# A change to a kernel

A Trainium2 kernel in Tile. Each change is traced through the code before it is run; then its result is given, and at the end why.

## The inputs

From the reference program:

~~~python
D_MODEL = 1024
BATCH = 1
SEQ = 128
DEPTH = 4
DEC_BATCH = 1
DEC_SEQ = 256
PAST_LEN = 128
GRID_W = 64
N_MIXERS = 4
HEAD_DIM = 64
ROPE_THETA = 10000.0
Q_BLOCK = 128
WINDOW = 128
EPS = 1e-6
NEG_INF = -1e30
A_HEADS = D_MODEL // (2 * HEAD_DIM)
A_VDIM = 2 * HEAD_DIM
GQA_HEADS = D_MODEL // HEAD_DIM
GQA_KV_HEADS = GQA_HEADS // 4
GQA_GROUP = GQA_HEADS // GQA_KV_HEADS
D_KDIM = 128
D_HEADS = D_MODEL // D_KDIM
D_VDIM = D_MODEL // D_HEADS
D_FDIM = D_HEADS * D_KDIM
CHUNK = 64
D_FF = -(-8 * D_MODEL // (3 * 256)) * 256
N_LAYERS_A = (DEPTH + 3) // 4
N_LAYERS_B = (DEPTH + 2) // 4
N_LAYERS_C = (DEPTH + 1) // 4
N_LAYERS_D = DEPTH // 4
kernel_name = 'hybrid_diffusion_prefix_trunk_step'
~~~

The reference program's inputs, by name, type and shape:

~~~text
x_prompt: float32 [1, 128, 1024]
x_sample: float32 [1, 256, 1024]
c: float32 [1, 1024]
cache_a_k: float32 [1, 1, 128, 16, 64]
cache_a_v: float32 [1, 1, 128, 8, 128]
cache_b_k: float32 [1, 1, 128, 4, 64]
cache_b_v: float32 [1, 1, 128, 4, 64]
cache_c_k: float32 [1, 1, 128, 4, 64]
cache_c_v: float32 [1, 1, 128, 4, 64]
state_d: float32 [1, 1, 2, 8, 128, 128]
c_ctx: float32 [1024]
norm_mix: float32 [4, 1024]
norm_ffn: float32 [4, 1024]
w_ada: float32 [4, 1024, 6144]
b_ada: float32 [4, 6144]
w_ffn_gate: float32 [4, 1024, 2816]
w_ffn_up: float32 [4, 1024, 2816]
w_ffn_down: float32 [4, 2816, 1024]
w_qkv_a: float32 [1, 1024, 3072]
w_o_a: float32 [1, 1024, 1024]
qn_a: float32 [1, 64]
kn_a: float32 [1, 64]
subln_a: float32 [1, 128]
lam_q1_a: float32 [1, 64]
lam_k1_a: float32 [1, 64]
lam_q2_a: float32 [1, 64]
lam_k2_a: float32 [1, 64]
w_qkv_b: float32 [1, 1024, 1536]
w_o_b: float32 [1, 1024, 1024]
qn_b: float32 [1, 64]
kn_b: float32 [1, 64]
sink_b: float32 [1, 16]
w_qkv_c: float32 [1, 1024, 1536]
w_o_c: float32 [1, 1024, 1024]
qn_c: float32 [1, 64]
kn_c: float32 [1, 64]
w_in_d: float32 [1, 1024, 5120]
w_o_d: float32 [1, 1024, 1024]
gn_d: float32 [1, 128]
lb_logits_d: float32 [2, 4, 1024]
~~~

## The kernel

This version passes the check below. Parts that the changes do not touch are left out, as marked.

~~~python
from contextlib import ExitStack, contextmanager, nullcontext
import numpy as np
import concourse.bass as bass
import concourse.tile as tile
from concourse import mybir
from concourse._compat import with_exitstack
F32 = mybir.dt.float32
F32R = mybir.dt.float32r
BF16 = mybir.dt.bfloat16
AF = mybir.ActivationFunctionType
ALU = mybir.AluOpType
AX = mybir.AxisListType
PSUM = bass.MemoryType.PSUM
D = 1024
KC = 8
TOK = 384
NP = 128
DFF = 2816
HALF = 11
EPS = 1e-6
UC = 1024
NX = TOK + 2
LOOKM = (3,3,3,4)
LOOKW = (3,4,4)
LOOKF = (4,4,4,4)
RAW_BUFS = 4
W_BUFS = 5
ADA_BUFS = 3
ADA_GROUPS = (1, 0, 2, 4, 3, 5)
SCALE_PE = (0, 1, 2)
PACE = ((0, 1, 2, 3),) * 3
LIM0 = 42
WARM = 16
DMAQ = "aawaawaacw"
PSCH = (4,4,5,5,5,6,6,7,7,7,8,8,9,9,9,10,10)
ILN = (0,0,0,0,0,1,1,2)
POPS = 2
IL0 = (0,0,0,0,0,0,1,0)
ADA_PE = ((4, 0), (4, 1), (4, 3), (4, 4), (4, 5), (4, 7), (3, 0), (3, 1), (3, 3), (3, 4), (3, 5), (3, 7))
ADA_QKV = ((0, 0, 1, 0, 0, 0, 1, 0),) * 4
ADA_A = (((0.5,1),),((0.5,1),),((1.6,2),),(),((0.5,1),),((1.6,2),))
HOLD = 7
ADA_PRIO = -100
HCOL = (0, 1024, 2048, 4096)
SPLIT_PRIO = -100
ADL = 2
FIN = ((1, 1.4), (1, 3.05), (2, 1.15), (2, 1.25), (2, 1.4), (2, 1.6))
EV = (4, 6)
GA = (1, 3, 5, 7)
LIMF = 8
LATE = 3
RS = (0,1,2,4)
N7 = 4
PREP = 3
RK = (1.0, 1.1, 1.2, 1.3, 1.5, 2.5, 5.5)
DBANKS = dict(acc=(4, 5, 1, 2, 3), tr=(7, 0, 6))
RMS_AT = 1
ATT_A = (2, 3, 1, 1, 2, 1, 0)
ATT_B = (3, 4, 2, 1, 1, 3, 0)
LN_EXP = "natural_log_exp_and_others"
SILU = "silu_and_others"
SIGM = "sigmoid_and_others"
def wo_first(li):
    return 5 if li == 3 else 4
def wo_order(li):
    n = wo_first(li)
    if li < 3:
        return [(k, d) for k in range(KC) for d in range(n)] + [(k, d) for d in range(n, 8) for k in range(KC)]
    last = KC - 1
    order = [(k, d) for k in range(last) for d in range(n)] + [(k, n) for k in range(last)]
    return order + [(last, d) for d in range(n + 1)] + [(k, d) for d in range(n + 1, 8) for k in range(KC)]
def hgrn_order():
    n = 8 - LATE
    seq = [(h, i) for h in range(n) for i in range(4)]
    return seq + [(h, i) for h in range(n, 8) for i in range(3)] + [(h, 3) for h in range(n, 8)]
def down_order():
    last = HALF - 1
    order = [(k, d) for d in (0, 1) for k in range(last)] + [(last, 0), (last, 1)]
    return order + [(k, d) for d in range(2, 8) for k in range(HALF)]
def slice_cols(li):
    if li == 0:
        return [0, 1536, 512, 2560]
    if li == 3:
        return [3072, 3584]
    return [0, 1024, 512]
def block_list():
    out = []
    for li in range(4):
        if li == 0:
            out += [("in", 0, k, c0, 512) for k in range(KC) for c0 in (2048, 1024)]
        if li == 3:
            out += [("in", li, k, c0, 128) for k in range(KC) for c0 in HCOL]
        for c0 in slice_cols(li):
            for k in range(KC):
                out.append(("in", li, k, c0, 512))
        if li == 3:
            for h, i in hgrn_order()[4:]:
                for k in range(KC):
                    out.append(("in", li, k, HCOL[i] + h * 128, 128))
        for k, d in wo_order(li):
            out.append(("o", li, k, d * 128, 128))
        for half in range(2):
            f0 = half * HALF
            rest = f0
            if half == 0:
                rest = f0 + 4
                for f in (f0, f0 + 2):
                    for k in range(KC):
                        for j in (f, f + 1):
                            out.append(("gate", li, k, j * 128, 128))
                            out.append(("up", li, k, j * 128, 128))
            for f in range(rest, f0 + HALF):
                for m in ("gate", "up"):
                    for k in range(KC):
                        out.append((m, li, k, f * 128, 128))
            for k, d in down_order():
                out.append(("down", li, f0 + k, d * 128, 128))
    return out
def ada_list():
    out = []
    for c in range(8):
        out += [(0, 0, c, True), (0, 1, c, c in SCALE_PE)]
    out += [(0, g, c, (g, c) in ADA_PE) for g in ADA_GROUPS[2:] for c in range(8)]
    return out + [(li, g, c, False) for li in (1, 2, 3) for g in ADA_GROUPS for c in range(8)]
@with_exitstack
def trunk(ctx: ExitStack, tc: tile.TileContext, a):
    nc = tc.nc
    V, S, G, T = nc.vector, nc.scalar, nc.gpsimd, nc.tensor
    const = ctx.enter_context(tc.tile_pool(name="const", bufs=1))
    big = ctx.enter_context(tc.tile_pool(name="big", bufs=1))
    wp = ctx.enter_context(tc.tile_pool(name="wp", bufs=W_BUFS))
    wk = ctx.enter_context(tc.tile_pool(name="wk", bufs=5))
    sm = ctx.enter_context(tc.tile_pool(name="sm", bufs=4))
    ada_ctx = ctx.enter_context(ExitStack())
    adap = ada_ctx.enter_context(tc.tile_pool(name="adap", bufs=1))
    pp = ctx.enter_context(tc.tile_pool(name="pp", bufs=1, space=PSUM))
# ... lines 137 to 149 left out
    def bank(kind="acc"):
# ... lines 151 to 153 left out
    def tbank():
        return bank("tr")
# ... lines 156 to 174 left out
    n_units = sum(b[4] for b in blocks) // UC
    st = dict(dma=0, split=0, blk=0, col=0, raw={}, hi={}, lo={}, look=3)
    def w_dma():
# ... lines 178 to 181 left out
        t = wp.tile([128, UC], F32, name="raw", tag="raw", bufs=RAW_BUFS)
# ... lines 183 to 191 left out
        S.copy(out=hi, in_=st["raw"][u])
# ... lines 193 to 219 left out
    def mod_tile(li):
        if li not in mods:
            mods[li] = sm.tile([128, 48, 2], F32, name="mod", tag="mod", bufs=2)
        return mods[li]
    dram = ctx.enter_context(tc.tile_pool(name="dram", bufs=1, space=bass.MemoryType.DRAM))
# ... lines 225 to 230 left out
        ad.update(pool=pool, cond=t, junk=pool.tile([128, UC], BF16, name="junk3"), load=192)
        while ada_dma():
            pass
    def ada_dma():
# ... lines 235 to 242 left out
        else:
            ad["held"] += 1
            t = ad["pool"].tile([128, D], F32, name="ada", tag="ada", bufs=ADA_BUFS)
# ... lines 246 to 248 left out
    def ada_finish(li, g):
        m = mod_of(li, g)
        V.tensor_tensor(out=m, in0=m, in1=bada[:, li, g * 8:g * 8 + 8].unsqueeze(2).to_broadcast([128, 8, 2]),
                        op=ALU.add)
        if g in (1, 4):
            V.scalar_tensor_tensor(out=m, in0=m, scalar=1.0,
                                   in1=norms[:, li, g // 4, :].unsqueeze(2).to_broadcast([128, 8, 2]),
                                   op0=ALU.add, op1=ALU.mult)
    def ada_parts():
# ... lines 258 to 268 left out
        def reduce(j):
            V.tensor_tensor_reduce(out=ad["junk"], in0=raw, in1=ad["cond"][:, j, :], op0=ALU.mult, op1=ALU.add,
# ... lines 271 to 273 left out
        def product():
            t = tbank()
            for k in range(KC):
                r = k % 4 * 32
                T.matmul(out=t[r:r + 32, 0:128], lhsT=condP[:, k, :], rhs=raw[:, k * 128:k * 128 + 128],
                         start=k < 4, stop=k >= 4)
            row = wk.tile([128, 128], F32, name="row", tag="row", bufs=1)
# ... lines 281 to 283 left out
        def turn(row):
            t = tbank()
            T.matmul(out=t[:, 0:2], lhsT=row, rhs=quarter, start=True, stop=True)
# ... lines 287 to 295 left out
    def ada_step(n=1):
        for _ in range(n):
# ... lines 298 to 301 left out
    def ada_until(li, g):
        end = max(i for i, e in enumerate(adas) if e[:2] == (li, g)) + 1
# ... lines 304 to 307 left out
    def rsqrt_parts(out, ss, scale, alloc):
# ... lines 309 to 312 left out
        def newton():
            V.tensor_scalar(out=v2, in0=ss, scalar1=-0.5 * scale, scalar2=-0.5 * EPS, op0=ALU.mult, op1=ALU.add)
            V.tensor_tensor(out=v2, in0=v2, in1=ln, op=ALU.mult)
            V.tensor_tensor(out=v2, in0=v2, in1=ln, op=ALU.mult)
            V.scalar_tensor_tensor(out=out, in0=v2, scalar=1.5, in1=ln, op0=ALU.add, op1=ALU.mult)
        return root, newton
    def rsqrt(out, ss, scale, shape, alloc):
        for part in rsqrt_parts(out, ss, scale, alloc):
            part()
    def mm3(out, lh, ll, rh, rl, start, stop):
        T.matmul(out=out, lhsT=lh, rhs=rh, start=start, stop=False)
        T.matmul(out=out, lhsT=lh, rhs=rl, start=False, stop=False)
        T.matmul(out=out, lhsT=ll, rhs=rh, start=False, stop=stop)
    nrm = {}
    def track(d):
        if d == 0:
            nrm["acc"] = wk.tile([128, TOK], F32, name="sqa", tag="sqa", bufs=1)
# ... lines 330 to 332 left out
        S.activation(out=sq, in_=x[:, d, :], func=AF.Square)
        V.tensor_tensor(out=nrm["acc"], in0=nrm["acc"], in1=sq, op=ALU.add)
    def x_update(d, ps, gate):
        for c0, c1, j in ((0, NP, 0), (NP, TOK, 1)):
            V.scalar_tensor_tensor(out=x[:, d, c0:c1], in0=ps[:, c0:c1], scalar=gate[:, d, j:j + 1],
                                   in1=x[:, d, c0:c1], op0=ALU.mult, op1=ALU.add)
    def pair(c, rows, lows):
# ... lines 340 to 343 left out
        row = rows[:, c % 2, :, :]
        n = 1 + (c in SCALE_PE)
        m = mod_tile(0)
        bank = [None]
# ... lines 348 to 351 left out
        def product():
            t = bank[0] = tbank()
            for g in range(n):
                for k in range(KC):
                    p = k % 4 * 32
                    T.matmul(out=t[p:p + 32, g * 128:g * 128 + 128], lhsT=condP[:, k, :],
                             rhs=raw[g][:, k * 128:k * 128 + 128], start=k < 4, stop=k >= 4)
            S.copy(out=row[:, 0:n, :], in_=t[:, 0:n * 128].rearrange("p (g n) -> p g n", g=n))
            if n == 1:
                for j in range(2):
                    V.tensor_tensor_reduce(out=junk, in0=raw[1], in1=condb[:, j, :], op0=ALU.mult, op1=ALU.add,
# ... lines 363 to 366 left out
        def turn():
            t = bank[0][:, 256:260]
            for g in range(n):
                T.matmul(out=t[:, 2 * g:2 * g + 2], lhsT=row[:, g, :], rhs=quarter, start=True, stop=True)
            V.tensor_copy(out=m[:, c:8 * n:8, :], in_=t[:, 0:2 * n].rearrange("p (g j) -> p g j", g=n))
            V.tensor_tensor(out=m[:, c:16:8, :], in0=m[:, c:16:8, :],
                            in1=bada[:, 0, c:16:8].unsqueeze(2).to_broadcast([128, 2, 2]), op=ALU.add)
            V.scalar_tensor_tensor(out=m[:, 8 + c, :], in0=m[:, 8 + c, :], scalar=1.0,
                                   in1=norms[:, 0, 0, c:c + 1].to_broadcast([128, 2]), op0=ALU.add, op1=ALU.mult)
        return product, turn
    def first_products(att, aside):
# ... lines 378 to 385 left out
        S.activation(out=condP[:, :, 0:2], in_=condT, func=AF.Silu)
        S.activation(out=crow, in_=crow, func=AF.Silu)
# ... lines 388 to 392 left out
        for _ in range(WARM):
            T.matmul(out=idle[:, 0:128], lhsT=ones, rhs=ones, start=True, stop=True)
        V.reduce_sum(out=quarter, in_=ident.rearrange("p (j i) -> p i j", i=32)[:, 0:2, :], axis=AX.X)
        ss = tbank()[:, :TOK]
        for c in range(KC):
            S.activation(out=sq[:, c, :], in_=x[:, c, :], func=AF.Square)
            if c % 2:
                V.tensor_tensor(out=sq[:, c, :], in0=sq[:, c - 1, :], in1=sq[:, c, :], op=ALU.add)
                T.matmul(out=ss, lhsT=ones, rhs=sq[:, c, :], start=c == 1, stop=c == KC - 1)
        r = wk.tile([128, TOK], F32, name="rn", tag="rn", bufs=1)
# ... lines 403 to 421 left out
        def products(k, i):
            wh, wl = take("in", 0, k, (2048, 1024)[i], 512, look=0 if k < KC - 1 else None)
            for p, (xs, ws) in enumerate(((hh, wh), (hh, wl), (hl, wh))):
                for t in range(3):
                    T.matmul(out=ps[3 * i + t], lhsT=xs[:, k, t * 128:t * 128 + 128], rhs=ws,
# ... lines 427 to 459 left out
    def modulated(c, r, sc, sh, hh, hl):
# ... lines 461 to 466 left out
        for c0, c1, j in ((0, NP, 0), (NP, TOK, 1)):
            ins = V.scalar_tensor_tensor(out=hl[:, c, c0:c1], in0=xr[:, c0:c1], scalar=sh[:, c, j:j + 1],
                                         in1=hh[:, c, c0:c1].bitcast(F32), op0=ALU.add, op1=ALU.subtract)
        if c == HOLD:
            hold["ada"] = ins.ins
    class Norm:
# ... lines 473 to 491 left out
        def rms(self):
            ss = tbank()[:, :TOK]
            T.matmul(out=ss, lhsT=ones, rhs=nrm["acc"], start=True, stop=True)
            self.r = wk.tile([128, TOK], F32, name="rn", tag="rn", bufs=1)
# ... lines 496 to 498 left out
        def scaled(self, ps):
            b = sm.tile([128, 2], F32, name="bx", tag="bx", bufs=8)
# ... lines 501 to 509 left out
    def proj_slices(li, hh, hl, cols, post, ids, step, pend=(), pops=1):
        pend = list(pend)
        for i, c0 in cols:
            ps = [bank_at(j) for j in ids[i]]
            for k in range(KC):
                step(i, k)
                for _ in range(pops):
# ... lines 517 to 519 left out
                for t in range(3):
                    c = slice(t * 128, t * 128 + 128)
                    T.matmul(out=ps[t], lhsT=hh[:, k, c], rhs=wh, start=k == 0, stop=False)
                    T.matmul(out=ps[t], lhsT=hh[:, k, c], rhs=wl, start=False, stop=False)
                for t in range(3):
                    c = slice(t * 128, t * 128 + 128)
                    T.matmul(out=ps[t], lhsT=hl[:, k, c], rhs=wh, start=False, stop=k == KC - 1)
# ... lines 527 to 531 left out
    def early(li, nd, ps, weights, hh, hl, step=0):
        todo = list(range(KC))
        for k in range(KC):
            for f, (wh, wl) in enumerate(weights(k)):
# ... lines 536 to 538 left out
            if k >= RMS_AT + 1:
                for _ in range(2):
# ... lines 541 to 543 left out
    def w_o(li, oh, ol, late):
# ... lines 545 to 551 left out
        for k, d in wo_order(li):
# ... lines 553 to 556 left out
            if d == n - 1 and k < KC:
                if k % 2:
                    ada_step(1)
                for _ in range(-(-len(late) // max(1, KC - 1 - k))):
# ... lines 561 to 570 left out
    def ffn(li, nd, pool):
        hh, hl = (pool.tile([128, KC, NX], F32R, name=n, tag=n) for n in ("fhh", "fhl"))
        gate = mod_of(li, 5)
        for half in range(2):
# ... lines 575 to 592 left out
            def evac_early(j, gp, up):
# ... lines 594 to 596 left out
                for c0, c1, j2 in ((0, NP, 0), (NP, TOK, 1)):
                    V.scalar_tensor_tensor(out=g[:, c0:c1], in0=u[:, c0:c1], scalar=bu[:, j2:j2 + 1],
                                           in1=g[:, c0:c1], op0=ALU.add, op1=ALU.mult)
# ... lines 600 to 613 left out
            for j in range(rest, HALF):
                ps = [bank() for _ in range(2)]
                for m, name in enumerate(("gate", "up")):
# ... lines 617 to 626 left out
            for k, d in down_order():
# ... lines 628 to 631 left out
                if k < HALF - 1:
                    continue
# ... lines 634 to 643 left out
    def attn_layer(li, att, nd):
# ... lines 645 to 663 left out
        def keys():
            return (big.tile([128, nkc, 512], F32, name="kT", tag="fh"),
                    big.tile([128, 4, vw], F32, name="vt", tag="fl"))
# ... lines 667 to 679 left out
        def load_caches():
            nc.sync.dma_start(out=kT[:, :, 0:128], in_=a["ck" + n])
            nc.sync.dma_start(out=vt[:, 0, :], in_=a["cv" + n])
        def prepare():
# ... lines 684 to 688 left out
            if diff:
                for i in range(2):
                    V.tensor_tensor_reduce(out=junk[:, 0:64], in0=lamv[:, 2 * i, :], in1=lamv[:, 2 * i + 1, :],
                                           op0=ALU.mult, op1=ALU.add, scale=1.0, scalar=0.0,
# ... lines 693 to 695 left out
                V.tensor_scalar(out=lam[:, 3:4], in0=lam[:, 2:3], scalar1=0.8 - 0.6, scalar2=-1.0,
                                op0=ALU.add, op1=ALU.mult)
                V.tensor_scalar(out=subg, in0=subg, scalar1=0.8, scalar2=None, op0=ALU.mult)
            if li == 1:
                V.tensor_copy(out=mk[:, 2, :], in_=ident)
                both = work()
                rest, part = both[:, 0:16], both[:, 16:32]
                V.tensor_copy(out=rest, in_=sink)
                for j in range(3):
                    V.tensor_copy(out=sink3, in_=rest)
                    if j == 0:
                        V.tensor_scalar(out=part, in0=sink3, scalar1=ident[:, 0:1], scalar2=None, op0=ALU.mult)
                    else:
                        V.scalar_tensor_tensor(out=part, in0=sink3, scalar=ident[:, j:j + 1], in1=part,
                                               op0=ALU.mult, op1=ALU.add)
                    V.tensor_tensor(out=rest, in0=rest, in1=sink3, op=ALU.subtract)
                V.tensor_copy(out=sink3, in_=part)
        def tiny():
            return sm.tile([128, 24], F32, name="tn", tag="tn", bufs=4)
        KPOS = (384, 128, 256)
        def post_norm(ps, which, col, nh, tchunk, copied=False):
# ... lines 717 to 722 left out
            def square(t):
                if t == 0:
                    xs["ss"] = sm.tile([128, 3, 8], F32, name="ss", tag="ss", bufs=2)
# ... lines 726 to 735 left out
            def norm():
                xs["r"] = sm.tile([128, 24], F32, name="rq", tag="rq", bufs=2)
# ... lines 738 to 747 left out
            def rot(t):
                def go():
# ... lines 750 to 767 left out
                    V.tensor_tensor(out=xh, in0=t1[:, :w], in1=t2[:, :w], op=ALU.add)
                return go
            def turn(t):
                def go():
                    tb = tbank()
                    nt = nh // 2
                    for j in range(nt):
                        T.transpose(tb[:, j * 128:j * 128 + 128], xs[t][:, j * 128:j * 128 + 128], ident)
# ... lines 776 to 792 left out
        def put_v(ps, c0, o, w):
            def go():
                for t in range(3):
                    S.copy(out=vt[:, VPOS[t], o:o + w], in_=ps[t][:, c0:c0 + w])
                nc.gpsimd.dma_start(out=a["v" + n][:, o:o + w], in_=vt[:, 3, o:o + w])
# ... lines 798 to 806 left out
        events, state, out, last = {}, {}, {}, [None]
        def at(e, rank, f, *args):
            events.setdefault(e, []).append((rank, len(events.get(e, [])), f, args))
        TORD = (1, 2, 0)
        def stats_of(c):
            if ("st", c) not in state:
                state["st", c] = sm.tile([128, 8, 6], F32, name="ast", tag="ast", bufs=3)
            return state["st", c]
        def scores(i, c, t):
# ... lines 816 to 818 left out
            maps = [bank("s") for _ in range(2)]
            for m, ps in enumerate(maps):
                lo = 64 * m
                T.matmul(out=ps[:, :nk], lhsT=qT[lo:lo + 64, c, t * 128:t * 128 + 128],
                         rhs=kT[lo:lo + 64, kc, k0:k0 + nk], start=True, stop=not masked)
            if masked:
                o = 256 if t == 1 else 128
                for ps in maps:
                    T.matmul(out=ps[:, o:o + 128], lhsT=mk[:, 2, :], rhs=mk[:, t - 1, :], start=False, stop=True)
            if li == 1:
                for m, ps in enumerate(maps):
                    hn = c // 4 * 8 + m * 4 + c % 4
                    T.matmul(out=ps[:, nk:nk + 1], lhsT=onesb, rhs=sink3[:, hn:hn + 1], start=True, stop=True)
            state["s", i] = [ps[:, :nk + (li == 1)] for ps in maps]
        def maxima(m, i, c, t):
            j, ps = 2 * t + m, state["s", i][m]
            V.tensor_reduce(out=stats_of(c)[:, 0, j:j + 1], in_=ps, op=ALU.max, axis=AX.X, negate=True)
        def exps(i, c, t):
            st_ = stats_of(c)
            state["p", i] = []
            for m, ps in enumerate(state.pop(("s", i))):
# ... lines 840 to 843 left out
                state["p", i].append(p[:, :w - (li == 1)])
        def inverse(i, c, t):
            j = slice(2 * t + int(diff), 2 * t + 2)
# ... lines 847 to 851 left out
        def combine(i, c, t):
            p = state["p", i]
            V.scalar_tensor_tensor(out=p[0], in0=p[1], scalar=stats_of(c)[:, 2, 2 * t:2 * t + 1], in1=p[0],
                                   op0=ALU.mult, op1=ALU.add)
        def divide(m, i, c, t):
            p, j = state["p", i][m], 2 * t + m
            last[0] = V.tensor_scalar(out=p, in0=p, scalar1=stats_of(c)[:, 2, j:j + 1], scalar2=None, op0=ALU.mult)
        def turn_p(i, c, t):
            p = state.pop(("p", i))
            w = 128 if t == 0 else TOK
            if diff:
                tb = tbank()
                for j in range(w // 128):
                    T.transpose(tb[:, j * 128:j * 128 + 128], p[0][:, j * 128:j * 128 + 128], ident)
                pt = att.tile([128, TOK], F32, name="pt", tag="pt", bufs=3)
                S.copy(out=pt[:, :w], in_=tb[:, :w])
                state["pt", i] = pt
                return
            if t == 0:
                tb = tbank()
                for m in range(2):
                    T.transpose(tb[:, m * 128:m * 128 + 128], p[m], ident)
                pt = att.tile([128, 256], F32, name="ptp", tag="ptp", bufs=2)
                S.copy(out=pt, in_=tb[:, :256])
                state["pt", i] = [pt[:, m * 128:m * 128 + 128] for m in range(2)]
                return
            if t == 1:
                state["pts", c] = [att.tile([128, 3, 256], F32, name="pts", tag="pts", bufs=2) for _ in range(2)]
            state["pt", i] = state["pts", c]
            for m in range(2):
                tb = tbank()
                for j in range(3):
                    T.transpose(tb[:, j * 128:j * 128 + 128], p[m][:, j * 128:j * 128 + 128], ident)
                S.copy(out=state["pts", c][m][:, :, (t - 1) * 128:t * 128],
                       in_=tb[:, :TOK].rearrange("p (k q) -> p k q", q=128))
        def pv(i, c, t):
            pt = state.pop(("pt", i))
            if ("o", c) not in state:
                state["o", c] = bank("o")
            o = state["o", c]
            if diff:
                kcs = (3,) if t == 0 else (0, 1, 2)
                for j, kc in enumerate(kcs):
                    T.matmul(out=o[:, t * 128:t * 128 + 128], lhsT=pt[:, j * 128:j * 128 + 128],
                             rhs=vt[:, kc, c * 128:c * 128 + 128], start=j == 0, stop=j == len(kcs) - 1)
# ... lines 897 to 899 left out
            for kc in (3,) if t == 0 else range(3):
                for m in range(2):
                    g = c // 4 * 2 + m
                    rows, vc = slice(m * 64, m * 64 + 64), slice(g * 64, g * 64 + 64)
                    if t == 0:
                        T.matmul(out=o[rows, 0:128], lhsT=vt[:, 3, vc], rhs=pt[m], start=True, stop=True)
                    else:
                        T.matmul(out=o[rows, 128:384], lhsT=vt[:, kc, vc], rhs=pt[m][:, kc, :],
                                 start=kc == 0, stop=kc == 2)
        def finish(c):
            o = state.pop(("o", c))[:, :TOK]
            st_ = state.pop(("st", c))
            if not diff:
                S.copy(out=out["oh"][:, c, :], in_=o)
                state["f", c] = o
                return
            osb = att.tile([128, TOK], F32, name="osb", tag="osb", bufs=2)
# ... lines 917 to 919 left out
            state["f", c] = o, st_, osb
        def finish_low(c):
            V.tensor_tensor(out=out["ol"][:, c, :], in0=state.pop(("f", c)), in1=out["oh"][:, c, :].bitcast(F32),
                            op=ALU.subtract)
        def finish_2(step, c):
            o, st_, osb = state["f", c]
# ... lines 926 to 929 left out
            elif step == 1:
                V.scalar_tensor_tensor(out=v, in0=ssq, scalar=1.0 / 128, in1=v, op0=ALU.mult, op1=ALU.add)
# ... lines 932 to 937 left out
            elif step == 4:
                V.scalar_tensor_tensor(out=y, in0=u, scalar=1.5, in1=y, op0=ALU.add, op1=ALU.mult)
            else:
# ... lines 941 to 943 left out
                state["osb", c] = osb
        def turn_o(c):
            oh, ol = out["oh"], out["ol"]
            osb = state.pop(("osb", c))
            tb = tbank()[:, :TOK]
            for t in range(3):
                T.transpose(tb[:, t * 128:t * 128 + 128], osb[:, t * 128:t * 128 + 128], ident)
# ... lines 951 to 968 left out
        for i, (c, t) in enumerate(items):
            args = (i, c, t)
            at(i, 0, scores, *args)
            if diff:
                at(i + 1, RK[0], inverse, *args)
                at(i, RK[1], maxima, 0, *args)
                at(i + 1, RK[2], coefficient, *args)
                at(i, RK[3], maxima, 1, *args)
                at(i + 1, RK[4], combine, *args)
                at(i, 3, exps, *args)
                for rank, what in ADA_A[i % len(ADA_A)]:
                    at(i, rank, fill, what)
                at(i + int(RK[6] < 0), abs(RK[6]), fill_end)
            else:
                at(i + 1, 1, maxima, 0, *args)
                at(i + 1, 1.1, maxima, 1, *args)
                at(i + 1, 3, exps, *args)
                at(i + cl, 3.1, inverse, *args)
                for m in range(2):
                    at(i + cl, 3.2, divide, m, *args)
            at(i + tl, r0 + 4, turn_p, *args)
            at(i + pl, r0 + 5, pv, *args)
            if i % 3 == 2:
                at(i + pl, r0 + 6, finish, c)
                if not diff:
                    at(i + pl + 1, 3.3, finish_low, c)
                if diff:
                    f = i + pl
                    for step_, (e, r) in enumerate(FIN):
                        at(f + e, r, finish_2, step_, c)
                    at(f + FIN[-1][0] + 1, r0 + 4.5, turn_o, c)
        place = [0]
        def advance():
            e = place[0]
            place[0] += 1
            for _, _, f, args in sorted(events.pop(e, []), key=lambda x: x[:2]):
                f(*args)
            return e
        if diff:
            banks(tr=(6, 7))
            with tc.manual_schedule(engines={mybir.EngineType.PE, mybir.EngineType.DVE}):
                hh, hl, ps = first_products(att, load_small)
            kT, vt = keys()
            qT = att.tile([128, KC, TOK], F32, name="qT", tag="qT")
            def step(i, k):
# ... lines 1014 to 1016 left out
                if i == 3:
                    for _ in range(IL0[k]):
# ... lines 1019 to 1024 left out
            pend = proj_slices(li, hh, hl, list(enumerate(slice_cols(li))), post, ids, step, pend)
        else:
            kT, vt = keys()
# ... lines 1028 to 1042 left out
            def turn_in():
                tm.extend(bank_at(i) for i in (3, 4, 5))
                for t in range(3):
                    for b in range(4):
                        T.transpose(tm[t][:, b * 128:b * 128 + 128], fm[b][:, t * 128:t * 128 + 128], ident)
            def step(i, k):
# ... lines 1049 to 1052 left out
                if i == 2:
                    for _ in range(ILN[k]):
# ... lines 1055 to 1062 left out
            pend = proj_slices(li, hh, hl, list(enumerate(rest, 1)), post, ids, step, pend, POPS)
# ... lines 1064 to 1070 left out
        for _ in range(n0):
            pend.pop(0)()
        with tc.manual_schedule(engines={mybir.EngineType.PE, mybir.EngineType.DVE}) if man else nullcontext():
            while place[0] < n_items + 1:
                i = advance()
                for _ in range(i % pend_at == 0 if diff else PSCH.count(i)):
# ... lines 1077 to 1086 left out
    def hgrn_layer(li, dp, nd):
        st["look"] = LOOKM[3]
        vt = dp.tile([128, 3, D], F32, name="vd", tag="vd")
        lbt = dp.tile([128, 2, 4, 8], F32, name="lbt", tag="lbt")
        nc.sync.dma_start(out=lbt, in_=a["lb"])
        rst = dp.tile([128, 2, TOK], F32, name="rst", tag="rst")
        nc.sync.dma_start(out=rst, in_=a["reset"])
        tri = dp.tile([128, 2, 64], F32, name="tri", tag="tri")
        nc.sync.dma_start(out=tri, in_=a["tri"])
        gn = dp.tile([128, 1], F32, name="gn", tag="gn")
        nc.sync.dma_start(out=gn, in_=a["gn"])
        attm = [dp.tile([128, 3, 128], F32, name=f"attm{d}", tag=f"attm{d}") for d in range(2)]
        for d in range(2):
            G.memset(attm[d], 0.0)
        mx = dp.tile([128, 2, 8], F32, name="mx", tag="mx")
        lb = dp.tile([128, 2, 8], F32, name="lbv", tag="lbv")
        oml = dp.tile([128, 2, 8], F32, name="oml", tag="oml")
        V.tensor_tensor(out=mx, in0=lbt[:, :, 0, :], in1=lbt[:, :, 1, :], op=ALU.max)
# ... lines 1105 to 1108 left out
        S.activation(out=lbt, in_=lbt, func=AF.Exp)
        V.tensor_tensor(out=mx, in0=lbt[:, :, 0, :], in1=lbt[:, :, 1, :], op=ALU.add)
        for i in (2, 3):
            V.tensor_tensor(out=mx, in0=mx, in1=lbt[:, :, i, :], op=ALU.add)
        V.reciprocal(out=mx, in_=mx)
        for i in range(4):
            V.tensor_tensor(out=lbt[:, :, i, :], in0=lbt[:, :, i, :], in1=mx, op=ALU.mult)
        V.tensor_tensor(out=lb, in0=lbt[:, :, 0, :], in1=lbt[:, :, 1, :], op=ALU.add)
        for i in (2, 3):
            V.tensor_tensor(out=lb, in0=lb, in1=lbt[:, :, i, :], op=ALU.add)
        V.tensor_tensor(out=lb, in0=lb, in1=lbt[:, :, 0, :], op=ALU.subtract)
        V.tensor_scalar(out=oml, in0=lb, scalar1=-1.0, scalar2=1.0, op0=ALU.mult, op1=ALU.add)
        def post(i, ps):
            def go(t):
                return lambda: S.copy(out=vt[:, t, i * 512:i * 512 + 512], in_=ps[t])
# ... lines 1124 to 1128 left out
        hs = {0: {i: nd.shifted(p) for i, p in enumerate(ps)}}
# ... lines 1130 to 1134 left out
        for f in proj_slices(li, hh, hl, list(enumerate(slice_cols(li))), post, ids, step):
# ... lines 1136 to 1139 left out
        def tiny():
            return sm.tile([128, 24], F32, name="tn", tag="tn", bufs=4)
        def tmp(tag, bufs):
            return dp.tile([128, TOK], F32, name=tag, tag=tag, bufs=bufs)
# ... lines 1144 to 1150 left out
        def gate_sig(h):
            gt = hs[h]["gt"] = tmp("gt", max(2, LATE))
# ... lines 1153 to 1155 left out
            V.scalar_tensor_tensor(out=gt, in0=hs[h][3], scalar=gn[:, 0:1], in1=gt, op0=ALU.mult, op1=ALU.mult)
        def last_gates():
            S.preload_act_table_set(SIGM)
            for h in range(8 - LATE, 8):
                gate_sig(h)
                gate_mul(h)
            S.preload_act_table_set(LN_EXP)
        def gates(h):
            q = hs[h]
            qp = q[0]
            qs = tmp("qs", 1)
            S.preload_act_table_set(SIGM)
            S.activation(out=qs, in_=qp, func=AF.Sigmoid)
            f = []
            for d in range(2):
                f.append(tmp(f"f{d}", 1))
                S.activation(out=f[d], in_=q[1 + d], func=AF.Sigmoid)
            if h < 8 - LATE:
                gate_sig(h)
            S.preload_act_table_set(LN_EXP)
            ks = []
            for d in range(2):
                V.tensor_scalar(out=f[d], in0=f[d], scalar1=oml[:, d, h:h + 1], scalar2=lb[:, d, h:h + 1],
                                op0=ALU.mult, op1=ALU.add)
                k = tmp(f"k{d}", 1)
                V.tensor_scalar(out=k, in0=f[d], scalar1=-1.0, scalar2=1.0, op0=ALU.mult, op1=ALU.add)
                ks.append(k)
                S.activation(out=f[d], in_=f[d], func=AF.Ln)
            V.tensor_tensor(out=qs, in0=qp, in1=qs, op=ALU.mult)
            if h < 8 - LATE:
                gate_mul(h)
            for d in range(2):
                cum, ec = tmp("cum", 1), tmp(f"qd{d}", 2)
                if d == 0:
                    V.tensor_tensor_scan(out=cum, data0=rst[:, 0, :], data1=f[d], initial=0.0,
                                         op0=ALU.mult, op1=ALU.add)
                else:
                    V.tensor_tensor_scan(out=cum[:, ::-1], data0=rst[:, 1, ::-1], data1=f[d][:, ::-1], initial=0.0,
                                         op0=ALU.mult, op1=ALU.add)
                e = 63 if d == 0 else 0
                c3 = cum.rearrange("p (c j) -> p c j", j=64)
                S.activation(out=ec, in_=cum, func=AF.Exp)
                V.tensor_tensor(out=f[d].rearrange("p (c j) -> p c j", j=64),
                                in0=c3[:, :, e:e + 1].to_broadcast([128, 6, 64]), in1=c3, op=ALU.subtract)
                S.activation(out=f[d], in_=f[d], func=AF.Exp)
                S.activation(out=cum, in_=cum, func=AF.Exp, scale=-1.0)
                dec = sm.tile([128, 6], F32, name="dec", tag="dec", bufs=4)
                V.tensor_copy(out=dec, in_=ec.rearrange("p (c j) -> p c j", j=64)[:, :, e])
                V.tensor_tensor(out=ec, in0=ec, in1=qs, op=ALU.mult)
                ko, ki = f[d], ks[d]
                V.tensor_tensor(out=ko, in0=f[d], in1=ks[d], op=ALU.mult)
                V.tensor_tensor(out=ki, in0=cum, in1=ks[d], op=ALU.mult)
                q["qd", d], q["ki", d], q["ko", d], q["dec", d] = ec, ki, ko, dec
            s0 = dp.tile([128, 2, 128], F32, name="s0", tag="s0", bufs=2)
            nc.gpsimd.dma_start(out=s0, in_=a["state"][h])
            q["s0"] = s0
        def rec_a(h):
            q = hs[h]
            at_ = tbank()
            for d in range(2):
                for t in range(3):
                    for c in range(2):
                        o = t * 128 + c * 64
                        T.matmul(out=at_[c * 64:c * 64 + 64, d * 192 + t * 64:d * 192 + t * 64 + 64],
                                 lhsT=q["ki", d][:, o:o + 64], rhs=q["qd", d][:, o:o + 64], start=True, stop=True)
            for d in range(2):
                for c in range(2):
                    r = slice(c * 64, c * 64 + 64)
                    V.tensor_tensor(out=attm[d][r, :, c * 64:c * 64 + 64],
                                    in0=at_[r, d * 192:d * 192 + 192].rearrange("p (t j) -> p t j", j=64),
                                    in1=tri[r, d, :].unsqueeze(1).to_broadcast([64, 3, 64]), op=ALU.mult)
                    if d:
                        V.tensor_tensor(out=attm[0][r, :, c * 64:c * 64 + 64], in0=attm[0][r, :, c * 64:c * 64 + 64],
                                        in1=attm[1][r, :, c * 64:c * 64 + 64], op=ALU.add)
            for d in range(2):
                tb = tbank()[:, :TOK]
                for t in range(3):
                    T.transpose(tb[:, t * 128:t * 128 + 128], q["ko", d][:, t * 128:t * 128 + 128], ident)
                kt = tmp(f"kt{d}", 1)
# ... lines 1235 to 1266 stand in the diff
            for t in range(3):
                T.matmul(out=o[:, t * 128:t * 128 + 128], lhsT=attm[0][:, t, :], rhs=vt[:, t, h * 128:h * 128 + 128],
                         start=t == 0, stop=False)
            todo = [[], []]
            for j in range(5):
                for d in range(2):
                    if j == 3:
                        c, s = ORD[d][4], q["sv"][:, d, 3, :]
                    elif j == 4:
                        c, s = (5 if d == 0 else 2), q["sv"][:, d, 2, :]
                    else:
                        c, s = ORD[d][j], q["s0"][:, d, :] if j == 0 else q["sv"][:, d, j - 1, :]
                    todo[c % 2].append((c, s, d))
            todo = [todo[i % 2][i // 2] for i in range(10)]
            for i, (c, s, d) in enumerate(todo):
                r = c % 2 * 64
                T.matmul(out=o[r:r + 64, c // 2 * 128:c // 2 * 128 + 128], lhsT=q["qd", d][:, c * 64:c * 64 + 64],
                         rhs=s, start=False, stop=i >= 8)
        def rec_d(h):
            q = hs[h]
            o = q["o"]
            ss, r = tiny(), tiny()
            sq = work()
            for t in range(3):
                S.activation(out=sq[:, t * 128:t * 128 + 128], in_=o[:, t * 128:t * 128 + 128], func=AF.Square,
                             accum_out=ss[:, t:t + 1])
            rsqrt(r[:, 0:3], ss[:, 0:3], 1.0 / 128, None, lambda: tiny()[:, 0:3])
            on = q["on"] = tmp("on", max(1, LATE))
            V.tensor_tensor(out=on.rearrange("p (t e) -> p t e", e=128),
                            in0=o[:, :TOK].rearrange("p (t e) -> p t e", e=128),
                            in1=r[:, 0:3].unsqueeze(2).to_broadcast([128, 3, 128]), op=ALU.mult)
        def rec_f(h):
            q = hs.pop(h)
            tb = tbank()[:, :TOK]
            for t in range(3):
                T.transpose(tb[:, t * 128:t * 128 + 128], q["on"][:, t * 128:t * 128 + 128], ident)
            r = q["on"]
            V.tensor_tensor(out=r, in0=tb, in1=q["gt"], op=ALU.mult)
            S.copy(out=oh[:, h, :], in_=r)
            V.tensor_tensor(out=ol[:, h, :], in0=r, in1=oh[:, h, :].bitcast(F32), op=ALU.subtract)
        seq = hgrn_order()
        slot = {x: n for n, x in enumerate(seq)}
        plan = {}
        def at(i, f):
            plan.setdefault(i, []).append(f)
        ready = [slot[h, 3 if h < 8 - LATE else 2] for h in range(8)]
        for h in range(8):
            n = ready[h + 1] if h < 7 else ready[7] + N7
            at(n, lambda h=h: rec_a(h))
            at(n + RS[0], lambda h=h: rec_b(h, 0))
# ... lines 1317 to 1323 stand in the diff
        for n, (h, i) in enumerate(seq):
            if h:
                proj(h, i)
            for f in plan.pop(n, []):
                f()
        late = []
        for i in sorted(plan):
            late += plan[i]
        return w_o(li, oh, ol, late)
    def body():
        nd = None
        for li in range(4):
            ad["limit"] = (LIM0, 144, 184, 184)[li]
            if li == 3:
                while ad["done"] < ad["load"]:
                    ada_step()
                ada_ctx.close()
            with ExitStack() as es:
                pool = es.enter_context(tc.tile_pool(name=f"mix{li}", bufs=1))
                nd = attn_layer(li, Att(pool), nd) if li < 3 else hgrn_layer(li, pool, nd)
            banks(acc=(2, 3, 4, 5, 0, 1) if li < 3 else (5, 1, 0, 2, 3, 4), tr=(6, 7))
            ad["limit"] = min((li + 2) * 48 - LIMF, ad["load"]) if li < 3 else 192
            st["look"] = LOOKF[li]
            with ExitStack() as es:
                if li == 3:
                    more_ada(es.enter_context(tc.tile_pool(name="ada3", bufs=1)))
                nd = ffn(li, nd, es.enter_context(tc.tile_pool(name=f"ffn{li}", bufs=1)))
    class Att:
        BUFS = dict(xh=3, p=7)
        def __init__(self, pool):
            self.pool = pool
        def tile(self, shape, dt, name, tag, bufs=None):
            return self.pool.tile(shape, dt, name=name, tag=tag, bufs=bufs or self.BUFS.get(tag, 1))
    cosin = const.tile([128, 2, 2, 64], F32, name="cosin")
    a0s = [big.tile([128, 4, D], F32, name="a0s", tag=tag) for tag in ("fh", "fl")]
    with tc.manual_schedule(engines={mybir.EngineType.Activation, mybir.EngineType.SP}):
        body()
def rope_constants():
    tok = np.arange(256)
    row, col = (tok // 64).astype(np.float32), (tok % 64).astype(np.float32)
    inv = (10000.0 ** (-np.arange(0, 32, 2, dtype=np.float32) / 32)).astype(np.float32)
    ang = np.stack([row[:, None] * inv, col[:, None] * inv], axis=1)
    cos, sin = np.cos(ang).astype(np.float32), np.sin(ang).astype(np.float32)
    c = np.stack([cos, cos], axis=2).reshape(256, 64)
    s = np.stack([-sin, sin], axis=2).reshape(256, 64)
    both = np.stack([c, s]).reshape(2, 2, 128, 64)
    return np.ascontiguousarray(both.transpose(2, 0, 1, 3)).reshape(128, 256)
def lay_out(inp):
    f = np.float32
    i = {k: np.asarray(v) for k, v in inp.items()}
    out = {}
    xc = np.concatenate([i["x_prompt"][0], i["x_sample"][0]], axis=0)
    out["x"] = xc.T.reshape(8, 128, 384).transpose(1, 0, 2)
    out["cond"] = np.stack([i["c_ctx"], i["c"][0]])
    out["bada"] = i["b_ada"].reshape(4, 48, 128).transpose(2, 0, 1)
    out["norms"] = np.stack([i["norm_mix"], i["norm_ffn"]], axis=1).reshape(4, 2, 8, 128).transpose(3, 0, 1, 2)
    out["ident"] = np.eye(128, dtype=f)
    heads = [h for j in range(8) for h in ((j // 4) * 8 + j % 4, (j // 4) * 8 + 4 + j % 4)]
    perm = np.concatenate([np.arange(h * 64, h * 64 + 64) for h in heads])
    win = [i["w_qkv_a"][0]]
    for m in ("b", "c"):
        w = i[f"w_qkv_{m}"][0]
        win.append(np.concatenate([w[:, :1024][:, perm], w[:, 1024:]], axis=1))
    win.append(i["w_in_d"][0])
    wo = [i[f"w_o_{m}"][0] for m in "abcd"]
    wo[1:3] = [w[perm] for w in wo[1:3]]
    mats = {"in": win, "o": wo, "gate": i["w_ffn_gate"], "up": i["w_ffn_up"], "down": i["w_ffn_down"]}
    blocks = block_list()
    total = sum(b[4] for b in blocks)
    pack = np.empty((total // UC, 128, UC), f)
    pos = 0
    for m, li, k, c0, w in blocks:
        u, o = divmod(pos, UC)
        pack[u, :, o:o + w] = mats[m][li][k * 128:(k + 1) * 128, c0:c0 + w]
        pos += w
    out["w"] = pack
    entries = ada_list()
    ada = np.empty((len(entries), 128, 1024), f)
    for n, (li, g, c, pe) in enumerate(entries):
        w = i["w_ada"][li][:, g * 1024 + c * 128:g * 1024 + c * 128 + 128]
        ada[n] = w.reshape(8, 128, 128).transpose(1, 0, 2).reshape(128, 1024) if pe else w.T
# ... lines 1405 to 1433 left out
    out["state"] = i["state_d"][0, 0].transpose(1, 2, 0, 3)
    return {k: np.ascontiguousarray(v) for k, v in out.items()}
OUTS = {
    "y": (128, 8, 384), "ka": (128, 1024), "va": (128, 1024), "kb": (128, 256), "vb": (128, 256),
    "kc": (128, 256), "vc": (128, 256), "new_d": (8, 128, 2, 128),
}
def kernel(**inputs):
# ... lines 1441 to 1456 left out
    y = np.ascontiguousarray(got["y"].transpose(1, 0, 2).reshape(1024, 384).T)
    return (
# ... lines 1459 to 1462 left out
        np.ascontiguousarray(got["new_d"].transpose(2, 0, 1, 3))[None, None],
    )
~~~

## The check

Each version is built for the chip and then run in the instruction-level simulator with its race detector on. The run must end, and the outputs must be finite and agree with the reference within bounds. A version can fail by a data race, a semaphore race, a deadlock, NaN or inf, wrong values, a read of memory that it has not written, or a refusal by the build. The simulator fills memory that was never written with NaN and refuses most reads of bytes that still belong to an earlier tile. Tile gives a tile its slot at its first write; tiles of one tag take their slots in the order in which the code first writes them, while other ready work may be reordered; a deadlock over slots is found when the kernel is built. The race detector takes semaphore waits and drains, with what follows from them, as order. Queue order serves between TensorE's matmuls and transposes, except in the row-tile case below; on another engine it does not order a compute instruction's write after an earlier compute instruction's read, whatever the distance. It also counts as data races, when nothing orders them, two engines on one PSUM bank and 32-partition quadrant, reads included; two matmuls from different row tiles of one tiling mode into one bank and quadrant; and two Pool instructions in which different Q7 cores both read or both write the same 16 partitions, the cores being counted from each operand's start partition. A wait on an engine's compute instruction covers its earlier compute instructions. Most reads of SBUF or PSUM bytes last written under another tensor's name are refused, padding included.

## Change 1, to the kernel above

~~~diff
--- before.py
+++ after.py
@@ -1235,32 +1235,37 @@
                 S.copy(out=kt, in_=tb)
                 q["kt", d] = kt
         ORD = ((2, 3, 4, 0, 1), (5, 4, 3, 1, 0))
-        def rec_b(h, d):
+        COUPLES = ((((0, 2), (0, 3)), ((0, 4), (0, 1))),
+                   (((0, 0), (1, 5)), ((1, 4), (1, 3)), ((1, 0), (1, 1))))
+        def rec_b(h, part):
             q = hs[h]
-            if d == 0:
+            if part == 0:
                 q["sv"] = dp.tile([128, 2, 5, 128], F32, name="sv", tag="sv", bufs=1)
-            sv = q["sv"]
+                q["kv"] = {}
+            sv, kv = q["sv"], q["kv"]
             bk = [tbank() for _ in range(2)]
-            at_ = {}
-            for c in ORD[d]:
-                used = sum(1 for cc in at_ if cc % 2 == c % 2)
-                out = at_[c] = bk[c % 2][:, used * 128:used * 128 + 128]
-                r = slice((c % 2) * 64, (c % 2) * 64 + 64)
-                t = c // 2
-                T.matmul(out=out, lhsT=q["kt", d][r, t * 128:t * 128 + 128], rhs=vt[r, t, h * 128:h * 128 + 128],
-                         start=True, stop=True)
-            prev = q["s0"][:, d, :]
-            for j in range(3):
+            with tc.manual_schedule(engines={mybir.EngineType.PE}):
+                for n, couple in enumerate(COUPLES[part]):
+                    for side, (d, c) in enumerate(couple):
+                        out = kv[d, c] = bk[side][:, n * 128:n * 128 + 128]
+                        r, t = slice(side * 64, side * 64 + 64), c // 2
+                        T.matmul(out=out, lhsT=q["kt", d][r, t * 128:t * 128 + 128],
+                                 rhs=vt[r, t, h * 128:h * 128 + 128], start=True, stop=True)
+            def state(d, j):
                 c = ORD[d][j]
+                if j == 3:
+                    V.tensor_copy(out=sv[:, d, 3, :], in_=kv[d, c])
+                    return
+                prev = q["s0"][:, d, :] if j == 0 else sv[:, d, j - 1, :]
                 V.scalar_tensor_tensor(out=sv[:, d, j, :], in0=prev, scalar=q["dec", d][:, c:c + 1],
-                                       in1=at_[c], op0=ALU.mult, op1=ALU.add)
-                prev = sv[:, d, j, :]
-            V.tensor_copy(out=sv[:, d, 3, :], in_=at_[ORD[d][3]])
-            c = ORD[d][4]
-            V.scalar_tensor_tensor(out=sv[:, d, 4, :], in0=sv[:, d, 3, :], scalar=q["dec", d][:, c:c + 1],
-                                   in1=at_[c], op0=ALU.mult, op1=ALU.add)
-            if d:
-                nc.gpsimd.dma_start(out=a["new_d"][h], in_=sv[:, :, 4, :])
+                                       in1=kv[d, c], op0=ALU.mult, op1=ALU.add)
+            if part == 0:
+                for j in range(3):
+                    state(0, j)
+                return
+            for d, j in ((0, 3), (0, 4), (1, 0), (1, 1), (1, 2), (1, 3), (1, 4)):
+                state(d, j)
+            nc.gpsimd.dma_start(out=a["new_d"][h], in_=sv[:, :, 4, :])
         def rec_c(h):
             q = hs[h]
             o = q["o"] = tbank()
@@ -1317,7 +1322,7 @@
             at(n + RS[1], lambda h=h: rec_b(h, 1))
             at(n + RS[2], lambda h=h: rec_c(h))
             at(n + RS[2], lambda h=h: rec_d(h))
-            at(n + RS[3] if h < 8 - LATE else max(n + RS[3], len(seq)), lambda h=h: rec_f(h))
+            at(n + RS[3] - (h >= 6 - LATE) if h < 8 - LATE else max(n + RS[3], len(seq)), lambda h=h: rec_f(h))
         for h in range(8):
             at(ready[h], lambda h=h: gates(h))
         at(slot[7, 3], last_gates)
~~~

### Trace

1. The diff, hunk by hunk.
- Hunk 1 rewrites `rec_b`. The argument becomes `part`. `COUPLES` gives 4 matmuls to part 0 and 6 to part 1, written to `bk[side][:, n*128:n*128+128]` in two `tbank()` banks, inside `tc.manual_schedule(engines={PE})`. The dict `q["kv"]` keeps the PSUM views. The states j=3,4 of d=0 move from part 0 to part 1. It touches `sv` (tag "sv", bufs=1), `kt0`, `kt1`, `vt`, `dec`, `s0` and `new_d`.
- Hunk 2 moves `rec_f(h)` one plan slot earlier for h with 6-LATE <= h < 8-LATE, that is h=3 and h=4. It touches the `tbank()` rotation and the tags "on" and "gt".

2. Does `side` equal `c % 2`? The old code took rows `(c % 2)*64`. Part 0 has (0,2),(0,4) on side 0 and (0,3),(0,1) on side 1. Part 1 has (0,0),(1,4),(1,0) on side 0 and (1,5),(1,3),(1,1) on side 1. The parity agrees for all ten. With `t = c // 2` the token rows are unchanged. d=0 covers {2,3,4,1,0}, which is `ORD[0]`; d=1 covers {5,4,3,0,1}, which is `ORD[1]`. The widest column end is n=2, 384 of 512 fp32.

3. Do two row tiles share a bank? Rows 0:64 always go to `bk[0]` and rows 64:128 to `bk[1]`, two consecutive draws from a three-bank rotation, so distinct. Each matmul has `start=True, stop=True` on its own columns. The Trainium skill, "PSUM — Partial Sum Buffer", states that the first flag clears bits and not data, so earlier columns in the bank survive.

4. Where is each `kv` entry read?
- Part 0 runs `state(0,0..2)` with c=2,3,4, all written in part 0.
- Part 1 runs (0,3) with c=0, written in part 1, then (0,4) with c=`ORD[0][4]`=1.
- `kv[0,1]` is written in part 0, n=1, side 1: `bk[1][:, 128:256]` of part 0. It is read only in part 1, one plan slot later (`RS[1]` = 1).
- (1,0..4) use c=5,4,3,1,0, all from part 1. `prev` for j=4 is `sv[:, d, 3, :]`, as before.
The old code read every PSUM view inside the call that drew the bank. One view now crosses the draws of part 1.

5. The rotation. `DBANKS` has `tr=(7, 0, 6)`, three banks. The line that applies it to this layer and the body of `bank` are left out. Label the draws by position modulo 3.
- `rec_a(h)` at slot n draws `at_` and two `tb`: positions p, p+1, p+2.
- `rec_b(h,0)` follows in the same slot: `bk` = p, p+1. `kv[0,1]` sits at p+1.
- With no draw in between, `rec_b(h,1)` takes p+2, p, and p+1 survives.
- With one draw in between, part 1 takes p, p+1 and its `bk[1]` is the bank of `kv[0,1]`. With two draws it takes p+1 as a `tb` already.
So with no draw between its two parts, each head keeps the bank of `kv[0,1]` out of part 1's draws.

6. The slots. `hgrn_order` puts (h,i) for h<5 at 4h+i, heads 5,6,7 with i<3 at 20–22, 23–25, 26–28, and the gates at 29,30,31; `len(seq)` = 32. `ready` = [3,7,11,15,19,22,25,28]. n for h=0..7 is 7, 11, 15, 19, 22, 25, 28, 32.

7. `rec_f` before and after. Within a slot the functions run in the order appended, so a lower h runs first.
- h=0,1,2: n+4 = 11, 15, 19. Each lands at the slot of the next head's `rec_a`, ahead of it.
- h=3: old 23, which is n+1 of h=4 and ahead of `rec_b(4,1)`; new 22, ahead of `rec_a(4)`.
- h=4: old 26, ahead of `rec_b(5,1)`; new 25, ahead of `rec_a(5)`.
- h=5: max(29,32)=32; h=6: 32; h=7: 36. At slot 32 the order is `rec_f(5)`, `rec_f(6)`, `rec_a(7)`, `rec_b(7,0)`.
Hunk 2 removes exactly the two draws that would have fallen between parts. `rec_d(3)` at 21 and `rec_d(4)` at 24 still precede them, so `q["on"]` exists; `gt` comes from `gates` at 15 and 19. `hs.pop(h)` follows every use of head h.

8. Other draws between the parts, heads 0 to 6. After `rec_b(h,0)` at slot n comes `gates(h+1)`, which has no `tbank()`. Slot n+1 starts with `proj`, whose lines are left out. `rec_c(h-1)` runs at n(h-1)+2: 9, 13, 17, 21, 24, 27, 30, none of them in {8,12,16,20,23,26,29,33}. `last_gates` at 31 draws no bank in its printed lines. For these heads part 1 takes p+2, p. Its `bk[1]` at p reuses part 0's `bk[0]`, whose views `kv[0,2]` and `kv[0,4]` were read in part 0.

9. Head 7 runs in `late` inside `w_o`. The list is `rec_f(5)`, `rec_f(6)`, `rec_a(7)`, `rec_b(7,0)`, `rec_b(7,1)`, `rec_c(7)`, `rec_d(7)`, `rec_f(7)`: 8 entries. The pop count is ceil(len/(7-k)): k=0 pops 2, k=1 pops 1 (6/6), k=2 pops `rec_b(7,0)`, k=3 pops `rec_b(7,1)`. At k=3, `if k % 2: ada_step(1)` runs between the parts. Does it draw a bank? `product` and `turn` in `ada_parts` do, but `ada_list` marks every entry of li 1–3 as not PE, and those use the VectorE `reduce`. Also `ad["limit"]` is 184 for li=3 and the loop `while ad["done"] < ad["load"]` ran before the layer. The rest of `w_o` is left out; its printed lines draw nothing from "tr".

10. Lifetime and deadlock. After part 1, `rec_c(h)` draws p+1 for `o`. Its matmuls come in program order after `state(0,4)`, so the release of that bank depends on VectorE reads of part 1, which depend on part 1 matmuls issued earlier on TensorE. No cycle forms. Part 1's third matmul waits on nothing later than part 0's VectorE states. The forced TensorE order within each block follows code order, and `manual_schedule` is used the same way with PE in `attn_layer`, nested in the outer one.

11. Rotation parity elsewhere. Draws per head stay at 3+2+2+1+1. `o` of head 3 is drawn at slot 21 and read by `rec_d(3)` in that slot; `rec_f(3)` reads only `on` and `gt`. Its earlier draw meets no live view.

12. Operands. `state` has `in0` in SBUF and `in1` in PSUM, one PSUM input, both from partition 0. `sv[:, :, 4, :]` is fully written by (0,4) and (1,4) before the `new_d` DMA. VectorE reading part 0's `bk[1]` happens while TensorE writes the two other banks.

13. Weighing. The indices, parities and recurrence match the old code. The riskiest new access is the read of `kv[0,1]` in part 1, whose bank stays out of part 1's draws under the three-bank rotation with no draw between the parts. The line `n + RS[3] - (h >= 6 - LATE)` closes it for h=4 and h=5, and the slot tables close it for the rest. The remaining doubt lies in unprinted `proj` and `w_o` lines and in two manual blocks for head 7. A pass is expected.

Verdict before the run: it passes the check (chance of passing: 80 in 100).

### Result

The version passed the check. It also gave the right result on a Trainium2 chip.

## Why change 1 passed

A near version failed with a data race:

~~~text
PsumBankConflict: PSUM bank conflict (core 0): PE WRITE(b6_14164) and the earlier PE WRITE(b6_14164) both use PSUM bank 1, partitions 0-31, and nothing orders them: the earlier instruction is PE instruction #7776 and engine PE is only synchronized with PE instructions through #7751. PSUM collision: two Tensor Engine matmuls from different row tiles (stationary operands at SBUF partitions 0 and 64, tiling mode 64x128) write the same PSUM bank quadrant (partitions 0-127 and 0-127) without ordering. The PE array runs different row tiles of one tiling mode concurrently; on trn2 this is NRT error 1004 (PSUM_COLLISION) at 4 or more fp32 columns per matmul and silently wrong sums at 1-2 columns.
[cut]
~~~

From that version to this one (the hunks that bear on the fault; one other is left out):

~~~diff
--- before.py
+++ after.py
@@ -1236,29 +1236,34 @@
                 q["kt", d] = kt
         ORD = ((2, 3, 4, 0, 1), (5, 4, 3, 1, 0))
-        COUPLES = (((0, 2), (1, 5)), ((1, 4), (0, 3)), ((0, 4), (1, 3)), ((0, 0), (1, 1)), ((1, 0), (0, 1)))
-        def rec_b(h):
+        COUPLES = ((((0, 2), (0, 3)), ((0, 4), (0, 1))),
+                   (((0, 0), (1, 5)), ((1, 4), (1, 3)), ((1, 0), (1, 1))))
+        def rec_b(h, part):
             q = hs[h]
-            sv = q["sv"] = dp.tile([128, 2, 5, 128], F32, name="sv", tag="sv", bufs=1)
-            bk = [tbank() for _ in range(3)]
-            homes = ((bk[2], bk[0], bk[0], bk[0], bk[0]), (bk[1], bk[1], bk[1], bk[1], bk[2]))
-            places = ((0, 0, 1, 2, 3), (0, 1, 2, 3, 1))
-            at_ = {}
+            if part == 0:
+                q["sv"] = dp.tile([128, 2, 5, 128], F32, name="sv", tag="sv", bufs=1)
+                q["kv"] = {}
+            sv, kv = q["sv"], q["kv"]
+            bk = [tbank() for _ in range(2)]
             with tc.manual_schedule(engines={mybir.EngineType.PE}):
-                for n, couple in enumerate(COUPLES):
+                for n, couple in enumerate(COUPLES[part]):
                     for side, (d, c) in enumerate(couple):
-                        o = places[side][n] * 128
-                        out = at_[d, c] = homes[side][n][:, o:o + 128]
+                        out = kv[d, c] = bk[side][:, n * 128:n * 128 + 128]
                         r, t = slice(side * 64, side * 64 + 64), c // 2
                         T.matmul(out=out, lhsT=q["kt", d][r, t * 128:t * 128 + 128],
                                  rhs=vt[r, t, h * 128:h * 128 + 128], start=True, stop=True)
-            for j in range(5):
-                for d in range(2):
-                    c = ORD[d][j]
-                    if j == 3:
-                        V.tensor_copy(out=sv[:, d, 3, :], in_=at_[d, c])
-                        continue
-                    prev = q["s0"][:, d, :] if j == 0 else sv[:, d, j - 1, :]
-                    V.scalar_tensor_tensor(out=sv[:, d, j, :], in0=prev, scalar=q["dec", d][:, c:c + 1],
-                                           in1=at_[d, c], op0=ALU.mult, op1=ALU.add)
+            def state(d, j):
+                c = ORD[d][j]
+                if j == 3:
+                    V.tensor_copy(out=sv[:, d, 3, :], in_=kv[d, c])
+                    return
+                prev = q["s0"][:, d, :] if j == 0 else sv[:, d, j - 1, :]
+                V.scalar_tensor_tensor(out=sv[:, d, j, :], in0=prev, scalar=q["dec", d][:, c:c + 1],
+                                       in1=kv[d, c], op0=ALU.mult, op1=ALU.add)
+            if part == 0:
+                for j in range(3):
+                    state(0, j)
+                return
+            for d, j in ((0, 3), (0, 4), (1, 0), (1, 1), (1, 2), (1, 3), (1, 4)):
+                state(d, j)
             nc.gpsimd.dma_start(out=a["new_d"][h], in_=sv[:, :, 4, :])
         def rec_c(h):
@@ -1314,8 +1319,9 @@
             n = ready[h + 1] if h < 7 else ready[7] + N7
             at(n, lambda h=h: rec_a(h))
-            at(n + RS[0], lambda h=h: rec_b(h))
-            at(n + RS[1], lambda h=h: rec_c(h))
-            at(n + RS[1], lambda h=h: rec_d(h))
-            at(n + RS[2] if h < 8 - LATE else max(n + RS[2], len(seq)), lambda h=h: rec_f(h))
+            at(n + RS[0], lambda h=h: rec_b(h, 0))
+            at(n + RS[1], lambda h=h: rec_b(h, 1))
+            at(n + RS[2], lambda h=h: rec_c(h))
+            at(n + RS[2], lambda h=h: rec_d(h))
+            at(n + RS[3] - (h >= 6 - LATE) if h < 8 - LATE else max(n + RS[3], len(seq)), lambda h=h: rec_f(h))
         for h in range(8):
             at(ready[h], lambda h=h: gates(h))
~~~

A bank shared by two row tiles was the easiest break. The Trainium skill, "PSUM — Partial Sum Buffer", states that TensorE writes from different row tiles into one bank and quadrant collide unless software orders them. The message states the same rule.

In the near version `homes` gives `bk[2]` to side 0 at n=0, `(0, 2)`, columns 0:128, and to side 1 at n=4, `(0, 1)`, columns 128:256. Their `lhsT` rows start at partitions 0 and 64, as the message reports, and both writes carry one name, b6_14164. These first and tenth matmuls are likely the pair. No reader of `bk[2]` stands between them, so only queue order separated them.

The passing line `out = kv[d, c] = bk[side][:, n * 128:n * 128 + 128]` keeps one row tile per drawn bank. With a three-bank rotation, part 1's `bk[1]` reuses part 0's `bk[0]` and changes row tile. That write follows the VectorE reads in `state(0, 0)` and `state(0, 2)`, which waited on the earlier matmuls.

The split makes `kv[0, 1]` live across calls. The term `- (h >= 6 - LATE)` moves `rec_f(3)` to slot 22 and `rec_f(4)` to slot 25, out from between the parts. No run shown here leaves that term out while keeping this split.

The trace in hindsight. Step 3 decided it: one row tile per bank through `bk[side]`. Step 13 ranked `kv[0,1]` as riskier; no run shown here tests that risk alone.

Step 5 is false in "With two draws it takes p+1 as a `tb` already": two draws take p+2 and p, and part 1's `bk[0]` then takes p+1. The conclusion for no draw between the parts stands.

Steps 5, 8 and 9 rested on left-out lines of `bank`, `proj`, `w_o` and `ada_step`. Step 10 rested on analogy with `attn_layer`, whose blocks name PE and DVE together. The pass settles these doubts, head 7 included.

To carry over. When matmuls whose `lhsT` starts at partitions 0 and 64 are repacked into PSUM banks, list the row tile of every write per bank, since disjoint columns and TensorE queue order do not separate two row tiles of one tiling mode in one bank and quadrant. When a PSUM view is read in a later call, count the rotation draws between its write and its read.
